# A change to a kernel

A Trainium2 kernel in Tile for eight cores. Each change is traced through the code before it is run; then its result is given, and at the end why.

## The inputs

From the reference program:

~~~python
D_MODEL = 1024
BATCH = 1
SEQ = 2048
DEPTH = 1
SSM_WIDTH = D_MODEL // 2
SSM_GROUP = 16
SSM_GROUPS = SSM_WIDTH // SSM_GROUP
SSM_STATE = 64
SB_HEAD_DIM = 64
SB_WIDTH = D_MODEL // 2
SB_HEADS = SB_WIDTH // SB_HEAD_DIM
MIX_WIDTH = SSM_WIDTH + SB_WIDTH
IN_WIDTH = SSM_WIDTH + 3 * SB_WIDTH
Q_BLOCK = 128
MEM_LEN = 256
XA_HEADS = 4
XA_HEAD_DIM = 128
XA_WIDTH = XA_HEADS * XA_HEAD_DIM
D_FF = 4 * D_MODEL
NORM_EPS = 1e-6
DT_MIN = 1e-3
DT_MAX = 1e-1
kernel_name = "hymba_s5_stickbreaking_block"
~~~

The reference program's inputs, by name, type and shape, before any split over the cores:

~~~text
x: bfloat16 [1, 2048, 1024]
mem: bfloat16 [1, 256, 1024]
g_mix: bfloat16 [1, 1024]
w_in: bfloat16 [1, 1024, 2048]
ssm_a_re: bfloat16 [1, 32, 64]
ssm_a_im: bfloat16 [1, 32, 64]
ssm_log_dt: bfloat16 [1, 32]
ssm_b_re: bfloat16 [1, 32, 64, 16]
ssm_b_im: bfloat16 [1, 32, 64, 16]
ssm_c_re: bfloat16 [1, 32, 16, 64]
ssm_c_im: bfloat16 [1, 32, 16, 64]
ssm_d: bfloat16 [1, 512]
ssm_w_glu: bfloat16 [1, 512, 512]
sb_g_q: bfloat16 [1, 64]
sb_g_k: bfloat16 [1, 64]
g_out_ssm: bfloat16 [1, 512]
g_out_sb: bfloat16 [1, 512]
w_out: bfloat16 [1, 1024, 1024]
g_xa: bfloat16 [1, 1024]
g_mem: bfloat16 [1, 1024]
xa_w_q: bfloat16 [1, 1024, 512]
xa_w_kv: bfloat16 [1, 1024, 1024]
xa_g_q: bfloat16 [1, 128]
xa_g_k: bfloat16 [1, 128]
xa_w_o: bfloat16 [1, 512, 1024]
g_mlp: bfloat16 [1, 1024]
w_up: bfloat16 [1, 1024, 4096]
w_down: bfloat16 [1, 4096, 1024]
~~~

## The kernel

This version passes the check below. Parts that the changes do not touch are left out, as marked.

~~~python
import numpy as np
import ml_dtypes
import concourse.bass as bass
from concourse import mybir
F32 = mybir.dt.float32
F16 = mybir.dt.float16
I32 = mybir.dt.int32
BF16 = mybir.dt.bfloat16
AF = mybir.ActivationFunctionType
OP = mybir.AluOpType
AX = mybir.AxisListType
P = 128
R = 8
GROUPS = [list(range(8))]
EPS = 1e-6
BSCALE = 32.0
MAGIC = 12582912.0
NRING = 19
TWO_PI = 6.283185307179586
def input_shard_spec():
    eight = ("core_a", "core_b", "hbm")
    return {
        "ssm_a_re": (None, eight, None),
        "ssm_a_im": (None, eight, None),
        "ssm_log_dt": (None, eight),
        "ssm_b_re": (None, eight, None, None),
        "ssm_b_im": (None, eight, None, None),
        "ssm_c_re": (None, eight, None, None),
        "ssm_c_im": (None, eight, None, None),
        "ssm_d": (None, eight),
    }
def bc(ap, n):
    return ap.unsqueeze(2).broadcast_to([ap.shape[0], ap.shape[1], n])
def kernel(tc, ins, outs):
    nc = tc.nc
    out = outs[0]
    V, A, G, T, S = nc.vector, nc.scalar, nc.gpsimd, nc.tensor, nc.sync
# ... lines 38 to 40 left out
    with es:
        sb = es.enter_context(tc.tile_pool(name="sb", bufs=1))
        wk = es.enter_context(tc.tile_pool(name="wk", bufs=2))
        ps = es.enter_context(tc.tile_pool(name="ps", bufs=2, space=bass.MemoryType.PSUM))
        es.enter_context(tc.manual_schedule())
        def big(name):
            return ps.tile([P, 2, 512], F32, name=name, tag="big", bufs=2)
        def ring(name):
            return sb.tile([P, 4096], BF16, name=name, tag="ring", bufs=NRING)
        def k2(name, shape=(P, 1024), dt=F16):
            return wk.tile(list(shape), dt, name=name, tag="k2", bufs=3)
        def k1(name, shape=(P, 512), dt=F16):
            return wk.tile(list(shape), dt, name=name, tag="k1", bufs=2)
        def bank(name, tag="s", dt=F32):
            return ps.tile([P, 512 if dt == F32 else 1024], dt, name=name, tag=tag, bufs=2)
# ... lines 56 to 61 left out
        NP_ = 17
        NPH = NP_ + 256
# ... lines 64 to 66 left out
        kidx_d = nc.inline_tensor(np.concatenate([np.tile(ks, (P, 1)), sgn], axis=1).astype(np.float32), "kidx")
        x_sb = [sb.tile([P, 1024], BF16, name=f"x{t}") for t in range(2)]
        for t in range(2):
            S.dma_start(x_sb[t][:], ins["x"][0, bass.ds(pid * P + 1024 * t, P), :])
        kc = sb.tile([P, 4 * P], BF16, name="kc")
        small = sb.tile([P, 2048], BF16, name="small", tag="y2")
        npos = [0]
        def tiny(rows, dt=BF16):
            npos[0] += P
            v = small[0:rows, npos[0] - P:npos[0]]
            return v if dt == BF16 else v.bitcast(dt)
        s5 = sb.tile([P, 2048], F32, name="s5", tag="x2t")
        pos = [0]
        def carve(shape, dt=F32):
            n = int(np.prod(shape))
            w = n if dt == F32 else (n + 1) // 2
            v = s5[:, pos[0]:pos[0] + w]
            pos[0] += w
            if dt != F32:
                v = v.bitcast(dt)[:, 0:n]
            if len(shape) == 2:
                v = v.rearrange("p (a b) -> p a b", a=shape[0])
            elif len(shape) == 3:
                v = v.rearrange("p (a b c) -> p a b c", a=shape[0], b=shape[1])
            return v
        gm, gst, gqs = tiny(8), tiny(26), tiny(2)
        ast, dsk, gso = tiny(8), tiny(1), tiny(8)
# ... lines 94 to 96 left out
        b_sb = carve([2, 4, 16], BF16)
        cst = carve([P], BF16)[0:64]
# ... lines 99 to 113 left out
        ident = kc[:, 0:P].bitcast(F16)
# ... lines 115 to 117 left out
        ORDER = (1, 0, 2, 3)
# ... lines 119 to 126 left out
        send1 = ring("send1")[:].bitcast(F16).rearrange("p (r t a i) -> p r t a i", r=8, t=2, a=2)
        memt = sb.tile([P, 2, 1024], BF16, name="memt", tag="yT")
# ... lines 129 to 137 left out
        spr = [ring(f"sp{i}")[:] for i in range(4)]
        ring_sp0 = spr[0]
        spb = [v.rearrange("p (u n) -> p u n", u=8) for v in spr]
        mg = sb.tile([P, 4096], BF16, name="mg", tag="mg")
# ... lines 142 to 146 left out
        def wo_src(c, hf):
            return ins["w_out"][0, 512 * hf:512 * hf + 512, c * 512:(c + 1) * 512].rearrange("(r p) n -> p r n", p=64)
# ... lines 149 to 156 left out
        tin = sb.tile([P, 16], F32, name="tin")
# ... lines 158 to 161 left out
        mhalf = sb.tile([P, 4], F32, name="mhalf")
        G.memset(mhalf[:], -0.5)
        def rpow(dst, src, scale, n, pool=True, scr=None, eps=EPS):
# ... lines 165 to 168 left out
            if scr is None:
                scr = [wk.tile([P, 4], F32, name=nm, tag=nm, bufs=1) for nm in ("nms", "nt")]
# ... lines 171 to 177 left out
        def sumsq(xt, h, ss, on_act):
            if on_act:
                A.activation(h, xt, AF.Square, accum_out=ss)
            else:
                V.tensor_tensor_reduce(h, xt, xt, 1.0, 0.0, OP.mult, OP.add, ss)
        def trans(h, name, gains, dst, tag):
            pt = ps.tile([P, 1024], F16, name="pt_" + name, tag=tag, bufs=2)
            for q in range(2):
                for k in range(4 * q, 4 * q + 4):
                    T.transpose(pt[:, k * P:(k + 1) * P], h[:, k * P:(k + 1) * P], ident)
                V.tensor_tensor(dst[:, 4 * q:4 * q + 4], pt[:, 512 * q:512 * q + 512].rearrange("p (k t) -> p k t", k=4),
                                bc(gains[:, 4 * q:4 * q + 4], P), OP.mult)
        def norm_T(xt, name, gains, dst, rs, tag="s"):
            h = k2("h")
            ss = wk.tile([P, 1], F32, name="ss", tag="ss", bufs=2)
            sumsq(xt, h[:], ss[:], True)
            rpow(rs, ss[:], 1.0 / 1024, 1)
            V.tensor_scalar(h[:], xt, rs, None, OP.mult)
            yield
            trans(h, name, gains, dst, tag)
            yield
        def scaled_T(t, name, gains, dst):
            h, junk = k2("h"), k2("junk")
            V.tensor_scalar(h[:], x2[t], rx[:, t:t + 1], None, OP.mult)
            ss = wk.tile([P, 1], F32, name="ss", tag="ss", bufs=2)
            A.activation(junk[:], x2[t], AF.Square, accum_out=ss[:])
            trans(h, name, gains, dst, "big")
            V.tensor_scalar(ss[:], ss[:], 1.0 / 1024, EPS, OP.mult, OP.add)
            return ss
        def run(*gens):
            gens = list(gens)
            while gens:
                for g_ in list(gens):
                    try:
                        next(g_)
                    except StopIteration:
                        gens.remove(g_)
        def take(g_, n):
            for _ in range(n):
                try:
                    next(g_)
                except StopIteration:
                    return
        def run2(main, n, other):
            for _ in other:
                take(main, n)
            for _ in main:
                pass
        def par(*gens):
            gens = list(gens)
            while gens:
                for g_ in list(gens):
                    try:
                        next(g_)
                    except StopIteration:
                        gens.remove(g_)
                yield
        def chain(*gens):
            for g_ in gens:
                yield from g_
        gm16, gq16, af = tiny(8, F16), tiny(2, F16), k1("af", (8, P), F32)[:]
        i32 = carve([8])[0:8]
        V.tensor_copy(gm16, gm)
        ptg0 = bank("ptg0", dt=F16, tag="o")
        T.transpose(ptg0[:, 0:8], gm16, ident[0:8, 0:8])
        gmT = sb.tile([P, 8], F32, name="gmT")
        V.tensor_copy(gmT[:], ptg0[:, 0:8])
        V.tensor_copy(i32, ident[0:8, 0:8])
        V.tensor_copy(gq16, gqs)
        V.tensor_copy(af, ast)
        hT = [sb.tile([P, 8, P], F16, name=f"hT{t}", tag=f"hT{t}") for t in range(2)]
        run(*[norm_T(x_sb[t][:], f"a{t}", gmT[:], hT[t][:], rx[:, t:t + 1]) for t in range(2)])
        V.tensor_tensor(rx2, rx, rx, OP.mult)
        V.tensor_scalar(ep2, rx2, EPS, None, OP.mult)
        pta = bank("pta", tag="o")
        T.transpose(pta[:, 0:8], af, i32)
        ptq0 = bank("ptq0", dt=F16, tag="o")
        T.transpose(ptq0[:, 0:2], gq16, ident[0:2, 0:2])
        gqk = sb.tile([P, 2], F32, name="gqk")
        lam, dt_, ld, rd = carve([2, 4]), carve([4]), carve([2, 4]), carve([4])
        mag = carve([4, NP_])
        ssc = carve([2, 4 * NP_]).rearrange("p a (g k) -> p a g k", g=4)
        ap_ = carve([2, 4 * NP_]).rearrange("p a (g k) -> p a g k", g=4)
        sxf = sxr[:].bitcast(F32)
        BAz = sxr[:, 0:2048].bitcast(F16).rearrange("p (g s n) -> p g s n", g=4, s=8)
        u1, u2 = (sxf[:, 1024 + 512 * i:1536 + 512 * i].rearrange("p (g s c) -> p g s c", g=4, s=8) for i in range(2))
        bb, bA = carve([2, 4, 16]), carve([2, 4, 16])
        t4 = carve([4, 16])
        sm = carve([6, 4])
        phf = ring_sp0.bitcast(F32)
        pf, pr_ = (phf[:, 1024 * i:1024 * i + 1024].rearrange("p (g c) -> p g c", g=4) for i in range(2))
        sinr, cosr = tab[:, 0], tab[:, 1]
        def pw(a, i, lo, n):
            return ap_[:, i, :, lo:lo + n].unsqueeze(3).broadcast_to([P, 4, n, 16])
        def rep(v, n):
            return v.unsqueeze(2).broadcast_to([P, 4, n, 16])
        def kb_(lo, n):
            return kidx[:, lo:lo + n].unsqueeze(1).broadcast_to([P, 4, n])
        def frac(f_, r_, lo, n):
            V.tensor_tensor(f_, kb_(lo, n), bc(ld[:, 1], n), OP.mult)
            V.tensor_scalar(r_, f_, MAGIC, MAGIC, OP.add, OP.subtract)
            V.tensor_tensor(f_, f_, r_, OP.subtract)
        def cosine(tc_):
            G.tensor_tensor(tc_, tc_, tc_, OP.mult)
            G.tensor_scalar(tc_, tc_, -2.0, 1.0, OP.mult, OP.add)
        G.memset(BAz, 0.0)
        c16t = carve([2, P], F16)[0:64]
        cf = spr[1].bitcast(F32)
        v1, v2 = (cf[:, 512 * i:512 * i + 512].rearrange("p (g s c) -> p g s c", g=4, s=8) for i in range(2))
        cA = cf[:, 1024:1152].rearrange("p (i g c) -> p i g c", i=2, g=4)
        t4c = cf[:, 1152:1216].rearrange("p (g c) -> p g c", g=4)
        CA = cf[:, 1280:1536].bitcast(F16).rearrange("p (g s c) -> p g s c", g=4, s=8)
        Bz = cf[:, 1536:1792].bitcast(F16).rearrange("p (g n) -> p g n", g=4)
        CAz = misc[:, 0:2048].bitcast(F16).rearrange("p (g s n) -> p g s n", g=4, s=8)
        G.memset(CAz, 0.0)
        G.memset(Bz, 0.0)
        def prep():
            V.tensor_copy(lam, pta[:, 0:8].rearrange("p (a g) -> p a g", a=2))
            A.activation(dt_, ldt, AF.Exp)
            V.tensor_tensor(ld, lam, dt_.unsqueeze(1).broadcast_to([P, 2, 4]), OP.mult)
            V.tensor_scalar(ld[:, 1], ld[:, 1], 1.0 / TWO_PI, None, OP.mult)
            V.tensor_tensor(mag, kb_(0, NP_), bc(ld[:, 0], NP_), OP.mult)
            V.tensor_scalar(rd, ld[:, 1], MAGIC, MAGIC, OP.add, OP.subtract)
            A.activation(mag, mag, AF.Exp)
            V.tensor_tensor(ld[:, 1], ld[:, 1], rd, OP.subtract)
            sfr = k1("sfr", (P, 2, 4, NP_), F32)
            frac(sfr[:, 0], sfr[:, 1], 0, NP_)
            A.activation(ssc[:, 0], sfr[:, 0], AF.Sin, scale=TWO_PI * (1 - 1e-7))
            A.activation(ssc[:, 1], sfr[:, 0], AF.Sin, scale=TWO_PI / 2)
            cosine(ssc[:, 1])
            V.tensor_copy(c16t[:, 0, 0:64], cst[:, 0:64])
            V.tensor_scalar(c16t[:, 0, 64:128], cst[:, 64:128], -1.0, None, OP.mult)
            V.tensor_scalar(c16t[:, 1, 0:64], cst[:, 64:128], -1.0, None, OP.mult)
            V.tensor_scalar(c16t[:, 1, 64:128], cst[:, 0:64], -1.0, None, OP.mult)
            V.tensor_copy(b_sb[64:128], b_sb[0:64])
            V.tensor_copy(gqk[:], ptq0[:, 0:2])
            V.tensor_tensor(gqk[:, 0:1], gqk[:, 0:1], gqk[:, 1:2], OP.mult)
            V.tensor_scalar(gqk[:, 0:1], gqk[:, 0:1], 64 ** -0.5, None, OP.mult)
            yield
            frac(pf, pr_, NP_, 256)
            A.activation(sinr, pf, AF.Sin, scale=kidx[:, NPH:NPH + 1])
            A.activation(cosr, pf, AF.Sin, scale=TWO_PI / 2)
            cosine(cosr)
            V.tensor_tensor(ap_[:, 0], mag, ssc[:, 1], OP.mult)
            V.tensor_tensor(ap_[:, 1], mag, ssc[:, 0], OP.mult)
            ptc = bank("ptc", dt=F16, tag="o")
            for i in range(2):
                T.transpose(ptc[:, i * 64:(i + 1) * 64], c16t[:, i], ident[0:64, 0:64])
            V.tensor_scalar(cA, ptc[:, 0:128].rearrange("p (i g c) -> p i g c", i=2, g=4),
                            1.0 / BSCALE, None, OP.mult)
            G.tensor_tensor(v1, rep(cA[:, 0], 8), pw(ap_, 0, 1, 8), OP.mult)
            G.tensor_tensor(v2, rep(cA[:, 1], 8), pw(ap_, 1, 1, 8), OP.mult)
            for g in range(4):
                G.tensor_tensor(CAz[:, g, :, 16 * g:16 * g + 16], v1[:, g], v2[:, g], OP.add)
            G.tensor_tensor(CA[:, :, 0, :], cA[:, 0], bc(ap_[:, 0, :, 0], 16), OP.mult)
            G.tensor_tensor(t4c, cA[:, 1], bc(ap_[:, 1, :, 0], 16), OP.mult)
            G.tensor_tensor(CA[:, :, 0, :], CA[:, :, 0, :], t4c, OP.add)
            G.tensor_tensor(CA[:, :, 1:8, :], v1[:, :, 0:7], v2[:, :, 0:7], OP.add)
            yield
            V.tensor_scalar(sm[:, 0], ap_[:, 0, :, 1], -1.0, None, OP.add)
            ai1 = ap_[:, 1, :, 1]
            V.tensor_tensor(sm[:, 1], lam[:, 0], lam[:, 0], OP.mult)
            V.tensor_tensor(sm[:, 2], lam[:, 1], lam[:, 1], OP.mult)
            V.tensor_tensor(sm[:, 1], sm[:, 1], sm[:, 2], OP.add)
            V.reciprocal(sm[:, 1], sm[:, 1])
            V.tensor_scalar(sm[:, 1], sm[:, 1], BSCALE, None, OP.mult)
            V.tensor_tensor(sm[:, 2], sm[:, 0], lam[:, 0], OP.mult)
            V.tensor_tensor(sm[:, 3], ai1, lam[:, 1], OP.mult)
            V.tensor_tensor(sm[:, 2], sm[:, 2], sm[:, 3], OP.add)
            V.tensor_tensor(sm[:, 4], sm[:, 2], sm[:, 1], OP.mult)
            V.tensor_tensor(sm[:, 2], ai1, lam[:, 0], OP.mult)
            V.tensor_tensor(sm[:, 3], sm[:, 0], lam[:, 1], OP.mult)
            V.tensor_tensor(sm[:, 2], sm[:, 2], sm[:, 3], OP.subtract)
            V.tensor_tensor(sm[:, 5], sm[:, 2], sm[:, 1], OP.mult)
            V.tensor_tensor(bb[:, 0], b_sb[:, 0], bc(sm[:, 4], 16), OP.mult)
            V.tensor_tensor(t4, b_sb[:, 1], bc(sm[:, 5], 16), OP.mult)
            V.tensor_tensor(bb[:, 0], bb[:, 0], t4, OP.subtract)
            V.tensor_tensor(bb[:, 1], b_sb[:, 1], bc(sm[:, 4], 16), OP.mult)
            V.tensor_tensor(t4, b_sb[:, 0], bc(sm[:, 5], 16), OP.mult)
            V.tensor_tensor(bb[:, 1], bb[:, 1], t4, OP.add)
            V.tensor_copy(bA[0:64, 0], bb[0:64, 0])
            V.tensor_scalar(bA[0:64, 1], bb[0:64, 1], -1.0, None, OP.mult)
            V.tensor_copy(bA[64:128, 0], bb[64:128, 1])
            V.tensor_copy(bA[64:128, 1], bb[64:128, 0])
            yield
            V.tensor_tensor(u1, rep(bA[:, 0], 8), pw(ap_, 0, 9, 8), OP.mult)
            V.tensor_tensor(u2, rep(bA[:, 1], 8), pw(ap_, 1, 9, 8), OP.mult)
            for g in range(4):
                V.tensor_tensor(BAz[:, g, :, 16 * g:16 * g + 16], u1[:, g], u2[:, g], OP.add)
            yield
        SLOT = {1: 0, 2: 2, 3: 3, 0: 1}
        def send_blocks(ab):
            for t in range(2):
                pt = bank("ptx", dt=F16)
                for h in range(8):
                    T.transpose(pt[:, h * P:(h + 1) * P],
                                pnt[:, t, h, 2 * ab:2 * ab + 2, :].rearrange("p a d -> p (a d)"), ident)
                pv = pt[:].rearrange("p (h t) -> p h t", h=8)
                if ab == 1:
                    V.tensor_scalar(send1[0:64, :, t, 1], pv[0:64], gqk[0:64, 0:1], None, OP.mult)
                    A.copy(send1[64:128, :, t, 1], pv[64:128])
                else:
                    A.copy(send1[0:64, :, t, 0], pv[0:64])
                    V.tensor_copy(send1[64:128, :, t, 0, :].rearrange("p h (s c) -> p h c s", s=8),
                                  pv[64:128].rearrange("p h (c s) -> p h c s", s=8))
        prp = prep()
        def proj(j):
            if j == 0:
                pj = [bank(f"pj0{t}", tag="o")[:] for t in range(2)]
            else:
                pjb = big(f"pj{j}")
                pj = [pjb[:, t] for t in range(2)]
            for t in range(2):
                for k in range(8):
                    T.matmul(pj[t], lhsT=hT[t][:, k], rhs=w_in[j][:, k], start=(k == 0), stop=(k == 7))
            src = [v.rearrange("p (h d) -> p h d", h=8) for v in pj]
            dst = pnt[:, :, :, SLOT[j], :]
            if j in (1, 2):
                s8 = wk.tile([P, 16], F32, name="s8", tag="s8", bufs=2)
                for t in range(2):
                    sq = k2("sq", (P, 8, 64), F32)
                    A.activation(sq[:], src[t], AF.Square)
                    V.tensor_reduce(s8[:, 8 * t:8 * t + 8], sq[:], AX.X, OP.add)
                rpow(s8[:], s8[:], 1.0 / 64, 16, False, scr16)
                yield
                for t in range(2):
                    V.tensor_tensor(dst[:, t], src[t], bc(s8[:, 8 * t:8 * t + 8], 64), OP.mult)
            else:
                A.copy(dst[:, 0], src[0])
                V.tensor_copy(dst[:, 1], src[1])
            yield
        q_, u_, k_, v_ = (proj(j) for j in ORDER)
        take(prp, 1)
        take(q_, 1)
        take(u_, 1)
        take(prp, 1)
        take(q_, 1)
        take(k_, 1)
        send_blocks(0)
        take(prp, 1)
        g16 = tiny(26, F16)
        V.tensor_copy(g16, gst)
        ptg = bank("ptg", dt=F16, tag="o")
        T.transpose(ptg[:, 0:26], g16, ident[0:26, 0:26])
        gT = sb.tile([P, 26], F32, name="gT")
        V.tensor_copy(gT[:], ptg[:, 0:26])
        V.tensor_tensor(gqk[:, 1:2], gT[:, 24:25], gT[:, 25:26], OP.mult)
        V.tensor_scalar(gqk[:, 1:2], gqk[:, 1:2], 128 ** -0.5, None, OP.mult)
        memT = [sb.tile([P, 8, P], F16, name=f"memT{t}", tag=f"hT{t}") for t in range(2)]
        mrs = wk.tile([P, 2], F32, name="mrs", tag="rs", bufs=2)
        mg_ = [norm_T(memt[:, t], f"m{t}", gT[:, 8:16], memT[t][:], mrs[:, t:t + 1]) for t in range(2)]
        for g_ in mg_:
            take(g_, 1)
        take(v_, 1)
        take(k_, 1)
        send_blocks(1)
        run(prp)
        for g_ in mg_:
            take(g_, 1)
        r1 = sb.tile([P, R, 2, 2, P], F16, name="r1", tag="r1")
        with tc.collective(replica_groups=GROUPS, shared_outs=[r1[:]], sems=1) as cc:
            (recv,) = cc.sems
            inc = cc.remote_dma_broadcast_einops(
                r1[:].rearrange("p r t a i -> p r (t a i)"),
                send1[:].rearrange("p r t a i -> p r (t a i)"),
                remote_sem=recv, rearrange="R p S f -> S p R f")
            cc.wait_inc(recv, inc, acquire=[r1[:]])
        go16 = tiny(8, F16)
        V.tensor_copy(go16, gso)
        ptg3 = bank("ptg3", dt=F16, tag="o")
        T.transpose(ptg3[:, 0:8], go16, ident[0:8, 0:8])
        goT = sb.tile([P, 8], F32, name="goT")
        V.tensor_scalar(goT[0:64], ptg3[0:64, 0:8], 0.5, None, OP.mult)
        V.tensor_copy(goT[64:128], ptg3[64:128, 0:8])
        for g in range(4):
            V.tensor_copy(Bz[:, g].rearrange("p (h n) -> p h n", h=2)[:, :, 16 * g:16 * g + 16],
                          BAz[:, g, 7, 16 * g:16 * g + 16].unsqueeze(1).broadcast_to([P, 2, 16]))
        pK = ps.tile([P, 8, 64], F32, name="pK", tag="s", bufs=2)
        for g in range(4):
            T.matmul(pK[:, :, 16 * g:16 * g + 16], lhsT=Bz[:, g], rhs=CA[:, g], start=True, stop=True)
        Kt = carve([8, 64], F16)
        d16 = tiny(1, F16)
        V.tensor_copy(d16, dsk)
        ptd = bank("ptd", dt=F16, tag="o")
        T.transpose(ptd[:, 0:1], d16, ident[0:1, 0:1])
        dT = carve([1])
        V.tensor_copy(dT, ptd[:, 0:1])
        V.memset(Kt[64:128, 0], 0.0)
        V.tensor_copy(Kt[0:64, 1:8], pK[0:64, 1:8])
        V.tensor_copy(Kt[64:128, 2:8], pK[64:128, 1:7])
        for h in range(2):
            V.scalar_tensor_tensor(Kt[64 * h:64 * h + 64, h], ident[64 * h:64 * h + 64, 64 * h:64 * h + 64],
                                   dT[64 * h:64 * h + 64], pK[64 * h:64 * h + 64, 0], OP.mult, OP.add)
        Min = sb.tile([P, 4, 4, P], F16, name="Min", tag="y2")
        for hb in range(2):
            ptm = bank("ptm", dt=F16)
            for i in range(8):
                g, m = 2 * hb + i // 4, i % 4
                T.transpose(ptm[:, i * P:(i + 1) * P], BAz[:, g, 2 * m:2 * m + 2].rearrange("p s n -> p (s n)"), ident)
            A.copy(Min[:, 2 * hb:2 * hb + 2], ptm[:].rearrange("p (g m n) -> p g m n", g=2, m=4))
        kxT = sb.tile([P, 4, 256], F16, name="kxT")
        vx = sb.tile([P, 2, 512], F16, name="vx")
        def mem_kv():
            kns = []
            for t in range(2):
                pk = [bank(f"pk{t}", tag="s"), bank(f"pv{t}", tag="o")]
                for c in range(2):
                    for k in range(8):
                        T.matmul(pk[c][:], lhsT=memT[t][:, k], rhs=wkv[c][:, k], start=(k == 0), stop=(k == 7))
                A.copy(vx[:, t], pk[1][:])
                src = pk[0][:].rearrange("p (h d) -> p h d", h=4)
                sq = k2("sqk", (P, 4, P), F32)
                A.activation(sq[:], src, AF.Square)
                s8 = wk.tile([P, 4], F32, name="s4", tag="s4", bufs=2)
                V.tensor_reduce(s8[:], sq[:], AX.X, OP.add)
                rpow(s8[:], s8[:], 1.0 / 128, 4, False)
                kn = k1("kn", (P, 4, P))
                V.tensor_tensor(kn[:], src, bc(s8[:], P), OP.mult)
                kns.append(kn)
                yield
            pt = bank("ptk", dt=F16, tag="o")
            for t in range(2):
                for h in range(4):
                    T.transpose(pt[:, (4 * t + h) * P:(4 * t + h + 1) * P], kns[t][:, h], ident)
            V.tensor_scalar(kxT[:].rearrange("p h (t m) -> p t h m", t=2), pt[:].rearrange("p (t h m) -> p t h m", t=2, h=4),
                            gqk[:, 1:2], None, OP.mult)
            yield
        kvg = mem_kv()
        take(kvg, 2)
        wup, wdn = [], []
        def load_mlp(n_up, n_dn):
            while len(wup) < n_up:
                b = len(wup)
                wup.append(ring(f"wup{b}")[:].rearrange("p (k n) -> p k n", k=8))
                S.dma_start(wup[b], wup_d[b])
            while len(wdn) < n_dn:
                b = len(wdn)
                wdn.append(ring(f"wdn{b}")[:].rearrange("p (f n) -> p f n", f=4))
                S.dma_start(wdn[b], wdn_d[b])
        def gate(ap):
            S.dma_start(scrap, ap)
# ... lines 519 to 525 left out
        def kblk(b):
            return r1[0:64, b % 8, b // 8, 1, :]
        def qblk(c, lo):
            r0 = (4 * c) % 8
            return r1[0:64, r0 + lo:r0 + 4, c // 2, 0, :]
        def spu(c, kb, n=1):
            u = (0, 4, 12, 24)[c] + kb
            u %= 32
            if n == 1:
                return spb[u // 8][:, u % 8]
            return spb[u // 8][:, u % 8:u % 8 + n]
        def soft(c):
            for i in (3, 2, 1, 0):
                kb = 4 * c + i
                pz = big("pz")
                w = 512 - P * i
                T.matmul(pz[:, 0, P * i:512], lhsT=kblk(kb), rhs=qblk(c, i), start=True, stop=True)
                T.matmul(pz[:, 0, P * i:P * i + P], lhsT=ident, rhs=negm, start=False, stop=True,
                         skip_group_check=True)
                A.activation(spu(c, kb)[:, P * i:512], pz[:, 0, P * i:512], AF.Softplus)
                yield
            for kb in range(4 * c - 1, -1, -2):
                pz = big("pz")
                for e in range(2):
                    T.matmul(pz[:, e], lhsT=kblk(kb - 1 + e), rhs=qblk(c, 0), start=True, stop=True)
                A.activation(spu(c, kb - 1, 2), pz[:], AF.Softplus)
                yield
        dvn = misc[:, 3072:4096].bitcast(F16).rearrange("p (b d) -> p b d", b=16)
        def attend(pair):
            st = {c: (bank(f"pS{c}"), bank(f"po{c}", tag="o")) for c in pair}
            late = {}
            def finish(c):
                if c not in late:
                    return
                kb, lo, pr, first = late.pop(c)
                pS, po = st[c]
                if kb > 0:
                    T.matmul(pS[:, lo:512], lhsT=triB, rhs=spu(c, kb)[:, lo:512],
                             start=False, stop=True, skip_group_check=True)
                T.matmul(po[64:128, lo:512], lhsT=dvn[:, kb], rhs=pr[:, lo:512],
                         start=first, stop=True, skip_group_check=True)
            for step in range(4 * pair[1] + 4):
                for c in pair:
# ... lines 569 to 577 left out
                    pr = wk.tile([P, 512], F16, name="pr", tag="pr", bufs=2)
# ... lines 579 to 585 left out
            for c in pair:
                t, r0 = c // 2, (4 * c) % 8
                pov = st[c][1][64:128, :].rearrange("p (r i) -> p r i", r=4)
                dst = yT[64:128, r0:r0 + 4, t, :]
                V.tensor_tensor(dst[:, :, 1:P], pov[:, :, 1:P], vT[:, r0:r0 + 4, t, 0:P - 1], OP.add)
                if r0:
                    V.tensor_tensor(dst[:, :, 0], pov[:, :, 0], vT[:, r0 - 1:r0 + 3, t, P - 1], OP.add)
                else:
                    V.tensor_tensor(dst[:, 1:4, 0], pov[:, 1:4, 0], vT[:, 0:3, t, P - 1], OP.add)
                    if t == 0:
                        V.tensor_copy(dst[:, 0:1, 0], pov[:, 0:1, 0])
                    else:
                        V.tensor_tensor(dst[:, 0:1, 0], pov[:, 0:1, 0], vT[:, 7:8, 0, P - 1], OP.add)
                yield
        X = sxf.rearrange("p (a g c) -> p a g c", a=2, g=4)
        Xr, X2 = X[:, 0], X[:, 1]
        U2 = sb.tile([P, 4, 256], F16, name="U2", tag="hT0")
# ... lines 603 to 608 left out
        for t in range(2):
            V.tensor_tensor(dv[:, t, :, 1:P], vT[:, :, t, 0:P - 1], vT[:, :, t, 1:P], OP.subtract)
            V.tensor_tensor(dv[:, t, 1:8, 0], vT[:, 0:7, t, P - 1], vT[:, 1:8, t, 0], OP.subtract)
        V.tensor_scalar(dv[:, 0, 0:1, 0], vT[:, 0:1, 0, 0], -1.0, None, OP.mult)
        V.tensor_tensor(dv[:, 1, 0:1, 0], vT[:, 7:8, 0, P - 1], vT[:, 0:1, 1, 0], OP.subtract)
        Sp = misc[:, 2048:3072].bitcast(F16).rearrange("p (g c) -> p g c", g=4)
        def s5_states():
            V.memset(Sp[:, :, 0:1], 0.0)
            for h in range(2):
                px = bank(f"px{h}")
                pxv = px[:].rearrange("p (b c) -> p b c", b=2)
                gs = slice(2 * h, 2 * h + 2)
                for g in range(2):
                    for m in range(4):
                        T.matmul(pxv[:, g], lhsT=Min[:, 2 * h + g, m], rhs=U2[:, m], start=(m == 0), stop=(m == 3))
                    yield
                V.tensor_tensor(Xr[:, gs], pxv, cosr[:, gs], OP.mult)
# ... lines 626 to 628 left out
                for g in range(2 * h, 2 * h + 2):
                    V.tensor_tensor_scan(Xr[:, g], mag[:, g, 8:9].broadcast_to([P, 256]), Xr[:, g], 0.0, OP.mult, OP.add)
                V.tensor_tensor(X2[0:64, gs], Xr[64:128, gs], sinr[64:128, gs], OP.mult)
                V.tensor_tensor(X2[64:128, gs], Xr[0:64, gs], sinr[0:64, gs], OP.mult)
                V.tensor_tensor(Xr[:, gs], Xr[:, gs], cosr[:, gs], OP.mult)
                V.tensor_tensor(Sp[:, gs, 1:256], Xr[:, gs, 0:255], X2[:, gs, 0:255], OP.subtract)
        sgen = chain(soft(0), soft(1), soft(2))
        take(sgen, 3)
        for _ in s5_states():
            take(sgen, 1)
        take(sgen, 3)
        run(kvg)
        ptv = bank("ptv", dt=F16, tag="o")
        for b in range(16):
            T.transpose(ptv[:, b * 64:(b + 1) * 64], dvT[64:128, b * P:(b + 1) * P], ident[64:128, 64:128])
        V.tensor_copy(dvn, ptv[:].rearrange("p (b d) -> p b d", b=16))
        run(sgen)
        yT = sb.tile([P, R, 2, P], F16, name="yT", tag="yT")
        pys = {}
        def s5_out():
            for q in range(2):
                py = big(f"py{q}")
                pys[q] = pyv = py[:].rearrange("p a (b c) -> p (a b) c", b=2)
                for s4 in range(4):
                    sp_ = q * 4 + s4
                    for m in range(sp_ // 2 + 1):
                        T.matmul(pyv[0:64, s4], lhsT=Kt[:, sp_ - 2 * m], rhs=U2[:, m], start=(m == 0), stop=False)
                    for g in range(4):
                        T.matmul(pyv[0:64, s4], lhsT=CAz[:, g, sp_], rhs=Sp[:, g], start=False, stop=(g == 3))
                    yield
        at = attend((0, 1))
        take(at, 4)
        for _ in s5_out():
            take(at, 1)
        run(at)
        for q in range(2):
# ... lines 665 to 668 left out
        y2 = sb.tile([P, R, 2, P], F16, name="y2", tag="y2")
        def exchange(dst, src):
            with tc.collective(replica_groups=GROUPS, shared_outs=[dst], sems=1) as cc:
                (recv,) = cc.sems
                inc = cc.remote_dma_broadcast_einops(dst, src, remote_sem=recv, rearrange="R p S f -> S p R f")
                cc.wait_inc(recv, inc, acquire=[dst])
        exchange(y2[64:128, :, 0, :], yT[64:128, :, 0, :])
        exchange(y2[0:64].rearrange("p r t i -> p r (t i)"), yT[0:64].rearrange("p r t i -> p r (t i)"))
        V.memset(ones, 1.0)
        x2t = sb.tile([P, 2, 1024], F32, name="x2t", tag="x2t")
        x2 = [x2t[:, t] for t in range(2)]
        def mixer_half(t, hf, yv, add_to, tag):
            lo = 64 * hf
            ysq, yw = k2("ysq", (P, 8, P)), k2("yw", (P, 8, P))
            V.tensor_tensor(yw[lo:lo + 64], yv, bc(goT[lo:lo + 64, :], P), OP.mult)
            V.tensor_tensor(ysq[lo:lo + 64], yv, yv, OP.mult)
            yield
            pa = big("pa")
            for c in range(2):
                for r in range(R):
                    T.matmul(pa[:, c], lhsT=yw[lo:lo + 64, r], rhs=wo[c][lo:lo + 64, r],
                             start=(r == 0), stop=(r == R - 1))
                if c == 0:
                    yield
            pst = big("pst") if tag == "big" else bank("pst", tag=tag)
            pv = pst[:, 0, 0:1] if tag == "big" else pst[:, 0:1]
            for r in range(R):
                T.matmul(pv, lhsT=ysq[lo:lo + 64, r], rhs=ones[lo:lo + 64, 0:1], start=(r == 0), stop=(r == R - 1))
# ... lines 697 to 700 left out
        def glu(t):
# ... lines 702 to 709 left out
            pt = ps.tile([P, 1024], F16, name="ptgl", tag="big", bufs=2)
# ... lines 711 to 715 left out
        def xattn(t, pool):
            h2T = sb.tile([P, 8, P], F16, name=f"h2T{t}", tag=f"hT{t}")
# ... lines 718 to 726 left out
            s8 = wk.tile([P, 4], F32, name="s4q", tag="s4", bufs=2)
# ... lines 728 to 733 left out
            pt = ps.tile([P, 1024], F16, name="ptq", tag="big", bufs=2)
# ... lines 735 to 743 left out
            mx = wk.tile([P, 4], F32, name="mx", tag="mx", bufs=2)
            V.tensor_reduce(mx[:], scv, AX.X, OP.max, negate=True)
            pe = k2("pe", (P, 4, 256))
            sm4 = wk.tile([P, 4], F32, name="sm4", tag="sm4", bufs=2)
# ... lines 748 to 755 left out
            pt = ps.tile([P, 1024], F16, name="ptp", tag="big", bufs=2)
# ... lines 757 to 779 left out
        def mlp_norm(t):
            h3T = sb.tile([P, 8, P], F16, name=f"h3T{t}", tag=f"hT{t}")
            act[t] = (sb.tile([P, 32, P], BF16, name=f"act{t}", tag=("r1", "mg")[t]), h3T)
            ss = scaled_T(t, f"f{t}", gT[:, 16:24], h3T)
            V.tensor_scalar(ss[:], ss[:], rx2[:, t:t + 1], None, OP.mult)
            V.reciprocal(cm[:, t:t + 1], ss[:])
            yield
        def mlp_up(t, act_ok):
            a, h3T = act[t]
            for fq in range(8):
                pu = ps.tile([P, 4, P], F32, name="pu", tag="o", bufs=2)
# ... lines 791 to 802 left out
        def mlp_down(t):
            a, _ = act[t]
            for c in range(2):
# ... lines 806 to 811 left out
                of = wk.tile([P, 512], BF16, name="of", tag="pr", bufs=2)
# ... lines 813 to 855 left out
~~~

## The check

Each version is built for the chip and then run in the instruction-level simulator with its race detector on. The run must end, and the outputs must be finite and agree with the reference within bounds. A version can fail by a data race, a semaphore race, a deadlock, NaN or inf, wrong values, a read of memory that it has not written, or a refusal by the build. The simulator fills memory that was never written with NaN and refuses most reads of bytes that still belong to an earlier tile. Tile gives a tile its slot at its first write; tiles of one tag take their slots in the order in which the code first writes them, while other ready work may be reordered; a deadlock over slots is found when the kernel is built.

## Change 1, to the kernel above

~~~diff
--- before.py
+++ after.py
@@ -273,16 +273,16 @@
             return v.unsqueeze(2).broadcast_to([P, 4, n, 16])
         def kb_(lo, n):
             return kidx[:, lo:lo + n].unsqueeze(1).broadcast_to([P, 4, n])
-        def frac(f_, r_, lo, n):
-            V.tensor_tensor(f_, kb_(lo, n), bc(ld[:, 1], n), OP.mult)
-            V.tensor_scalar(r_, f_, MAGIC, MAGIC, OP.add, OP.subtract)
-            V.tensor_tensor(f_, f_, r_, OP.subtract)
+        def frac(E, f_, r_, lo, n):
+            E.tensor_tensor(f_, kb_(lo, n), bc(ld[:, 1], n), OP.mult)
+            E.tensor_scalar(r_, f_, MAGIC, MAGIC, OP.add, OP.subtract)
+            E.tensor_tensor(f_, f_, r_, OP.subtract)
         def cosine(tc_):
             G.tensor_tensor(tc_, tc_, tc_, OP.mult)
             G.tensor_scalar(tc_, tc_, -2.0, 1.0, OP.mult, OP.add)
         G.memset(BAz, 0.0)
         c16t = carve([2, P], F16)[0:64]
-        cf = spr[1].bitcast(F32)
+        cf = spr[3].bitcast(F32)
         v1, v2 = (cf[:, 512 * i:512 * i + 512].rearrange("p (g s c) -> p g s c", g=4, s=8) for i in range(2))
         cA = cf[:, 1024:1152].rearrange("p (i g c) -> p i g c", i=2, g=4)
         t4c = cf[:, 1152:1216].rearrange("p (g c) -> p g c", g=4)
@@ -294,76 +294,66 @@
         def prep():
             V.tensor_copy(lam, pta[:, 0:8].rearrange("p (a g) -> p a g", a=2))
             A.activation(dt_, ldt, AF.Exp)
-            V.tensor_tensor(ld, lam, dt_.unsqueeze(1).broadcast_to([P, 2, 4]), OP.mult)
-            V.tensor_scalar(ld[:, 1], ld[:, 1], 1.0 / TWO_PI, None, OP.mult)
-            V.tensor_tensor(mag, kb_(0, NP_), bc(ld[:, 0], NP_), OP.mult)
-            V.tensor_scalar(rd, ld[:, 1], MAGIC, MAGIC, OP.add, OP.subtract)
+            G.tensor_tensor(ld, lam, dt_.unsqueeze(1).broadcast_to([P, 2, 4]), OP.mult)
+            G.tensor_scalar(ld[:, 1], ld[:, 1], 1.0 / TWO_PI, None, OP.mult)
+            G.tensor_tensor(mag, kb_(0, NP_), bc(ld[:, 0], NP_), OP.mult)
+            G.tensor_scalar(rd, ld[:, 1], MAGIC, MAGIC, OP.add, OP.subtract)
             A.activation(mag, mag, AF.Exp)
-            V.tensor_tensor(ld[:, 1], ld[:, 1], rd, OP.subtract)
+            G.tensor_tensor(ld[:, 1], ld[:, 1], rd, OP.subtract)
             sfr = k1("sfr", (P, 2, 4, NP_), F32)
-            frac(sfr[:, 0], sfr[:, 1], 0, NP_)
+            frac(G, sfr[:, 0], sfr[:, 1], 0, NP_)
             A.activation(ssc[:, 0], sfr[:, 0], AF.Sin, scale=TWO_PI * (1 - 1e-7))
             A.activation(ssc[:, 1], sfr[:, 0], AF.Sin, scale=TWO_PI / 2)
             cosine(ssc[:, 1])
-            V.tensor_copy(c16t[:, 0, 0:64], cst[:, 0:64])
-            V.tensor_scalar(c16t[:, 0, 64:128], cst[:, 64:128], -1.0, None, OP.mult)
-            V.tensor_scalar(c16t[:, 1, 0:64], cst[:, 64:128], -1.0, None, OP.mult)
-            V.tensor_scalar(c16t[:, 1, 64:128], cst[:, 0:64], -1.0, None, OP.mult)
-            V.tensor_copy(b_sb[64:128], b_sb[0:64])
+            G.tensor_copy(c16t[:, 0, 0:64], cst[:, 0:64])
+            G.tensor_scalar(c16t[:, 0, 64:128], cst[:, 64:128], -1.0, None, OP.mult)
+            G.tensor_scalar(c16t[:, 1, 0:64], cst[:, 64:128], -1.0, None, OP.mult)
+            G.tensor_scalar(c16t[:, 1, 64:128], cst[:, 0:64], -1.0, None, OP.mult)
+            G.tensor_copy(b_sb[64:128], b_sb[0:64])
             V.tensor_copy(gqk[:], ptq0[:, 0:2])
-            V.tensor_tensor(gqk[:, 0:1], gqk[:, 0:1], gqk[:, 1:2], OP.mult)
-            V.tensor_scalar(gqk[:, 0:1], gqk[:, 0:1], 64 ** -0.5, None, OP.mult)
-            yield
-            frac(pf, pr_, NP_, 256)
+            G.tensor_tensor(gqk[:, 0:1], gqk[:, 0:1], gqk[:, 1:2], OP.mult)
+            G.tensor_scalar(gqk[:, 0:1], gqk[:, 0:1], 64 ** -0.5, None, OP.mult)
+            yield
+            frac(V, pf, pr_, NP_, 256)
             A.activation(sinr, pf, AF.Sin, scale=kidx[:, NPH:NPH + 1])
             A.activation(cosr, pf, AF.Sin, scale=TWO_PI / 2)
             cosine(cosr)
-            V.tensor_tensor(ap_[:, 0], mag, ssc[:, 1], OP.mult)
-            V.tensor_tensor(ap_[:, 1], mag, ssc[:, 0], OP.mult)
-            ptc = bank("ptc", dt=F16, tag="o")
-            for i in range(2):
-                T.transpose(ptc[:, i * 64:(i + 1) * 64], c16t[:, i], ident[0:64, 0:64])
-            V.tensor_scalar(cA, ptc[:, 0:128].rearrange("p (i g c) -> p i g c", i=2, g=4),
-                            1.0 / BSCALE, None, OP.mult)
-            G.tensor_tensor(v1, rep(cA[:, 0], 8), pw(ap_, 0, 1, 8), OP.mult)
-            G.tensor_tensor(v2, rep(cA[:, 1], 8), pw(ap_, 1, 1, 8), OP.mult)
-            for g in range(4):
-                G.tensor_tensor(CAz[:, g, :, 16 * g:16 * g + 16], v1[:, g], v2[:, g], OP.add)
-            G.tensor_tensor(CA[:, :, 0, :], cA[:, 0], bc(ap_[:, 0, :, 0], 16), OP.mult)
-            G.tensor_tensor(t4c, cA[:, 1], bc(ap_[:, 1, :, 0], 16), OP.mult)
-            G.tensor_tensor(CA[:, :, 0, :], CA[:, :, 0, :], t4c, OP.add)
-            G.tensor_tensor(CA[:, :, 1:8, :], v1[:, :, 0:7], v2[:, :, 0:7], OP.add)
-            yield
-            V.tensor_scalar(sm[:, 0], ap_[:, 0, :, 1], -1.0, None, OP.add)
+            G.tensor_tensor(ap_[:, 0], mag, ssc[:, 1], OP.mult)
+            G.tensor_tensor(ap_[:, 1], mag, ssc[:, 0], OP.mult)
+            yield
+            G.tensor_scalar(sm[:, 0], ap_[:, 0, :, 1], -1.0, None, OP.add)
             ai1 = ap_[:, 1, :, 1]
-            V.tensor_tensor(sm[:, 1], lam[:, 0], lam[:, 0], OP.mult)
-            V.tensor_tensor(sm[:, 2], lam[:, 1], lam[:, 1], OP.mult)
-            V.tensor_tensor(sm[:, 1], sm[:, 1], sm[:, 2], OP.add)
+            G.tensor_tensor(sm[:, 1], lam[:, 0], lam[:, 0], OP.mult)
+            G.tensor_tensor(sm[:, 2], lam[:, 1], lam[:, 1], OP.mult)
+            G.tensor_tensor(sm[:, 1], sm[:, 1], sm[:, 2], OP.add)
             V.reciprocal(sm[:, 1], sm[:, 1])
-            V.tensor_scalar(sm[:, 1], sm[:, 1], BSCALE, None, OP.mult)
-            V.tensor_tensor(sm[:, 2], sm[:, 0], lam[:, 0], OP.mult)
-            V.tensor_tensor(sm[:, 3], ai1, lam[:, 1], OP.mult)
-            V.tensor_tensor(sm[:, 2], sm[:, 2], sm[:, 3], OP.add)
-            V.tensor_tensor(sm[:, 4], sm[:, 2], sm[:, 1], OP.mult)
-            V.tensor_tensor(sm[:, 2], ai1, lam[:, 0], OP.mult)
-            V.tensor_tensor(sm[:, 3], sm[:, 0], lam[:, 1], OP.mult)
-            V.tensor_tensor(sm[:, 2], sm[:, 2], sm[:, 3], OP.subtract)
-            V.tensor_tensor(sm[:, 5], sm[:, 2], sm[:, 1], OP.mult)
-            V.tensor_tensor(bb[:, 0], b_sb[:, 0], bc(sm[:, 4], 16), OP.mult)
-            V.tensor_tensor(t4, b_sb[:, 1], bc(sm[:, 5], 16), OP.mult)
-            V.tensor_tensor(bb[:, 0], bb[:, 0], t4, OP.subtract)
-            V.tensor_tensor(bb[:, 1], b_sb[:, 1], bc(sm[:, 4], 16), OP.mult)
-            V.tensor_tensor(t4, b_sb[:, 0], bc(sm[:, 5], 16), OP.mult)
-            V.tensor_tensor(bb[:, 1], bb[:, 1], t4, OP.add)
-            V.tensor_copy(bA[0:64, 0], bb[0:64, 0])
-            V.tensor_scalar(bA[0:64, 1], bb[0:64, 1], -1.0, None, OP.mult)
-            V.tensor_copy(bA[64:128, 0], bb[64:128, 1])
-            V.tensor_copy(bA[64:128, 1], bb[64:128, 0])
+            G.tensor_scalar(sm[:, 1], sm[:, 1], BSCALE, None, OP.mult)
+            G.tensor_tensor(sm[:, 2], sm[:, 0], lam[:, 0], OP.mult)
+            G.tensor_tensor(sm[:, 3], ai1, lam[:, 1], OP.mult)
+            G.tensor_tensor(sm[:, 2], sm[:, 2], sm[:, 3], OP.add)
+            G.tensor_tensor(sm[:, 4], sm[:, 2], sm[:, 1], OP.mult)
+            G.tensor_tensor(sm[:, 2], ai1, lam[:, 0], OP.mult)
+            G.tensor_tensor(sm[:, 3], sm[:, 0], lam[:, 1], OP.mult)
+            G.tensor_tensor(sm[:, 2], sm[:, 2], sm[:, 3], OP.subtract)
+            G.tensor_tensor(sm[:, 5], sm[:, 2], sm[:, 1], OP.mult)
+            G.tensor_tensor(bb[:, 0], b_sb[:, 0], bc(sm[:, 4], 16), OP.mult)
+            G.tensor_tensor(t4, b_sb[:, 1], bc(sm[:, 5], 16), OP.mult)
+            G.tensor_tensor(bb[:, 0], bb[:, 0], t4, OP.subtract)
+            G.tensor_tensor(bb[:, 1], b_sb[:, 1], bc(sm[:, 4], 16), OP.mult)
+            G.tensor_tensor(t4, b_sb[:, 0], bc(sm[:, 5], 16), OP.mult)
+            G.tensor_tensor(bb[:, 1], bb[:, 1], t4, OP.add)
+            G.tensor_copy(bA[0:64, 0], bb[0:64, 0])
+            G.tensor_scalar(bA[0:64, 1], bb[0:64, 1], -1.0, None, OP.mult)
+            G.tensor_copy(bA[64:128, 0], bb[64:128, 1])
+            G.tensor_copy(bA[64:128, 1], bb[64:128, 0])
             yield
             V.tensor_tensor(u1, rep(bA[:, 0], 8), pw(ap_, 0, 9, 8), OP.mult)
             V.tensor_tensor(u2, rep(bA[:, 1], 8), pw(ap_, 1, 9, 8), OP.mult)
             for g in range(4):
                 V.tensor_tensor(BAz[:, g, :, 16 * g:16 * g + 16], u1[:, g], u2[:, g], OP.add)
+            for g in range(4):
+                V.tensor_copy(Bz[:, g].rearrange("p (h n) -> p h n", h=2)[:, :, 16 * g:16 * g + 16],
+                              BAz[:, g, 7, 16 * g:16 * g + 16].unsqueeze(1).broadcast_to([P, 2, 16]))
             yield
         SLOT = {1: 0, 2: 2, 3: 3, 0: 1}
         def send_blocks(ab):
@@ -377,9 +367,9 @@
                     V.tensor_scalar(send1[0:64, :, t, 1], pv[0:64], gqk[0:64, 0:1], None, OP.mult)
                     A.copy(send1[64:128, :, t, 1], pv[64:128])
                 else:
-                    A.copy(send1[0:64, :, t, 0], pv[0:64])
-                    V.tensor_copy(send1[64:128, :, t, 0, :].rearrange("p h (s c) -> p h c s", s=8),
-                                  pv[64:128].rearrange("p h (c s) -> p h c s", s=8))
+                    V.tensor_copy(send1[0:64, :, t, 0], pv[0:64])
+                    A.copy(send1[64:128, :, t, 0, :].rearrange("p h (s c) -> p h c s", s=8),
+                           pv[64:128].rearrange("p h (c s) -> p h c s", s=8))
         prp = prep()
         def proj(j):
             if j == 0:
@@ -404,8 +394,22 @@
                     V.tensor_tensor(dst[:, t], src[t], bc(s8[:, 8 * t:8 * t + 8], 64), OP.mult)
             else:
                 A.copy(dst[:, 0], src[0])
-                V.tensor_copy(dst[:, 1], src[1])
-            yield
+                A.copy(dst[:, 1], src[1])
+            yield
+        def c_side():
+            ptc = bank("ptc", dt=F16, tag="o")
+            for i in range(2):
+                T.transpose(ptc[:, i * 64:(i + 1) * 64], c16t[:, i], ident[0:64, 0:64])
+            V.tensor_scalar(cA, ptc[:, 0:128].rearrange("p (i g c) -> p i g c", i=2, g=4),
+                            1.0 / BSCALE, None, OP.mult)
+            G.tensor_tensor(v1, rep(cA[:, 0], 8), pw(ap_, 0, 1, 8), OP.mult)
+            G.tensor_tensor(v2, rep(cA[:, 1], 8), pw(ap_, 1, 1, 8), OP.mult)
+            for g in range(4):
+                G.tensor_tensor(CAz[:, g, :, 16 * g:16 * g + 16], v1[:, g], v2[:, g], OP.add)
+            G.tensor_tensor(CA[:, :, 0, :], cA[:, 0], bc(ap_[:, 0, :, 0], 16), OP.mult)
+            G.tensor_tensor(t4c, cA[:, 1], bc(ap_[:, 1, :, 0], 16), OP.mult)
+            G.tensor_tensor(CA[:, :, 0, :], CA[:, :, 0, :], t4c, OP.add)
+            G.tensor_tensor(CA[:, :, 1:8, :], v1[:, :, 0:7], v2[:, :, 0:7], OP.add)
         q_, u_, k_, v_ = (proj(j) for j in ORDER)
         take(prp, 1)
         take(q_, 1)
@@ -413,8 +417,10 @@
         take(prp, 1)
         take(q_, 1)
         take(k_, 1)
+        take(prp, 1)
         send_blocks(0)
-        take(prp, 1)
+        take(k_, 1)
+        take(v_, 1)
         g16 = tiny(26, F16)
         V.tensor_copy(g16, gst)
         ptg = bank("ptg", dt=F16, tag="o")
@@ -428,8 +434,6 @@
         mg_ = [norm_T(memt[:, t], f"m{t}", gT[:, 8:16], memT[t][:], mrs[:, t:t + 1]) for t in range(2)]
         for g_ in mg_:
             take(g_, 1)
-        take(v_, 1)
-        take(k_, 1)
         send_blocks(1)
         run(prp)
         for g_ in mg_:
@@ -442,39 +446,6 @@
                 send1[:].rearrange("p r t a i -> p r (t a i)"),
                 remote_sem=recv, rearrange="R p S f -> S p R f")
             cc.wait_inc(recv, inc, acquire=[r1[:]])
-        go16 = tiny(8, F16)
-        V.tensor_copy(go16, gso)
-        ptg3 = bank("ptg3", dt=F16, tag="o")
-        T.transpose(ptg3[:, 0:8], go16, ident[0:8, 0:8])
-        goT = sb.tile([P, 8], F32, name="goT")
-        V.tensor_scalar(goT[0:64], ptg3[0:64, 0:8], 0.5, None, OP.mult)
-        V.tensor_copy(goT[64:128], ptg3[64:128, 0:8])
-        for g in range(4):
-            V.tensor_copy(Bz[:, g].rearrange("p (h n) -> p h n", h=2)[:, :, 16 * g:16 * g + 16],
-                          BAz[:, g, 7, 16 * g:16 * g + 16].unsqueeze(1).broadcast_to([P, 2, 16]))
-        pK = ps.tile([P, 8, 64], F32, name="pK", tag="s", bufs=2)
-        for g in range(4):
-            T.matmul(pK[:, :, 16 * g:16 * g + 16], lhsT=Bz[:, g], rhs=CA[:, g], start=True, stop=True)
-        Kt = carve([8, 64], F16)
-        d16 = tiny(1, F16)
-        V.tensor_copy(d16, dsk)
-        ptd = bank("ptd", dt=F16, tag="o")
-        T.transpose(ptd[:, 0:1], d16, ident[0:1, 0:1])
-        dT = carve([1])
-        V.tensor_copy(dT, ptd[:, 0:1])
-        V.memset(Kt[64:128, 0], 0.0)
-        V.tensor_copy(Kt[0:64, 1:8], pK[0:64, 1:8])
-        V.tensor_copy(Kt[64:128, 2:8], pK[64:128, 1:7])
-        for h in range(2):
-            V.scalar_tensor_tensor(Kt[64 * h:64 * h + 64, h], ident[64 * h:64 * h + 64, 64 * h:64 * h + 64],
-                                   dT[64 * h:64 * h + 64], pK[64 * h:64 * h + 64, 0], OP.mult, OP.add)
-        Min = sb.tile([P, 4, 4, P], F16, name="Min", tag="y2")
-        for hb in range(2):
-            ptm = bank("ptm", dt=F16)
-            for i in range(8):
-                g, m = 2 * hb + i // 4, i % 4
-                T.transpose(ptm[:, i * P:(i + 1) * P], BAz[:, g, 2 * m:2 * m + 2].rearrange("p s n -> p (s n)"), ident)
-            A.copy(Min[:, 2 * hb:2 * hb + 2], ptm[:].rearrange("p (g m n) -> p g m n", g=2, m=4))
         kxT = sb.tile([P, 4, 256], F16, name="kxT")
         vx = sb.tile([P, 2, 512], F16, name="vx")
         def mem_kv():
@@ -502,8 +473,40 @@
             V.tensor_scalar(kxT[:].rearrange("p h (t m) -> p t h m", t=2), pt[:].rearrange("p (t h m) -> p t h m", t=2, h=4),
                             gqk[:, 1:2], None, OP.mult)
             yield
+        go16 = tiny(8, F16)
+        V.tensor_copy(go16, gso)
+        ptg3 = bank("ptg3", dt=F16, tag="o")
+        T.transpose(ptg3[:, 0:8], go16, ident[0:8, 0:8])
+        goT = sb.tile([P, 8], F32, name="goT")
+        V.tensor_scalar(goT[0:64], ptg3[0:64, 0:8], 0.5, None, OP.mult)
+        V.tensor_copy(goT[64:128], ptg3[64:128, 0:8])
+        d16 = tiny(1, F16)
+        V.tensor_copy(d16, dsk)
+        ptd = bank("ptd", dt=F16, tag="o")
+        T.transpose(ptd[:, 0:1], d16, ident[0:1, 0:1])
+        dT = carve([1])
+        V.tensor_copy(dT, ptd[:, 0:1])
         kvg = mem_kv()
         take(kvg, 2)
+        Min = sb.tile([P, 4, 4, P], F16, name="Min", tag="y2")
+        for hb in range(2):
+            ptm = bank("ptm", dt=F16)
+            for i in range(8):
+                g, m = 2 * hb + i // 4, i % 4
+                T.transpose(ptm[:, i * P:(i + 1) * P], BAz[:, g, 2 * m:2 * m + 2].rearrange("p s n -> p (s n)"), ident)
+            A.copy(Min[:, 2 * hb:2 * hb + 2], ptm[:].rearrange("p (g m n) -> p g m n", g=2, m=4))
+        c_side()
+        Kt = carve([8, 64], F16)
+        def lag_kernels():
+            pK = ps.tile([P, 8, 64], F32, name="pK", tag="o", bufs=2)
+            for g in range(4):
+                T.matmul(pK[:, :, 16 * g:16 * g + 16], lhsT=Bz[:, g], rhs=CA[:, g], start=True, stop=True)
+            V.memset(Kt[64:128, 0], 0.0)
+            V.tensor_copy(Kt[0:64, 1:8], pK[0:64, 1:8])
+            V.tensor_copy(Kt[64:128, 2:8], pK[64:128, 1:7])
+            for h in range(2):
+                V.scalar_tensor_tensor(Kt[64 * h:64 * h + 64, h], ident[64 * h:64 * h + 64, 64 * h:64 * h + 64],
+                                       dT[64 * h:64 * h + 64], pK[64 * h:64 * h + 64, 0], OP.mult, OP.add)
         wup, wdn = [], []
         def load_mlp(n_up, n_dn):
             while len(wup) < n_up:
@@ -638,6 +641,7 @@
             take(sgen, 1)
         take(sgen, 3)
         run(kvg)
+        lag_kernels()
         ptv = bank("ptv", dt=F16, tag="o")
         for b in range(16):
             T.transpose(ptv[:, b * 64:(b + 1) * 64], dvT[64:128, b * P:(b + 1) * P], ident[64:128, 64:128])
~~~

### Trace

1. The hunks, in order.
- `frac` takes an engine argument. `cf` moves from `spr[1]` to `spr[3]` (tag `ring`), carrying `v1`, `v2`, `cA`, `t4c`, `CA` and `Bz`.
- `prep`: most small Vector operations become Pool operations. The C part leaves stage 2, and the `Bz` copies join the last stage.
- `send_blocks(0)` swaps its Vector and Scalar copies. `proj` for j=0,3 makes both copies on Scalar.
- `c_side()` is new (`ptc`, tag `o`).
- The takes of `prp`, `k_` and `v_` move.
- The `go16`, `d16`, `Min` and `Kt` blocks move. `pK` changes tag from `s` to `o` and sits in `lag_kernels()`, called after `run(kvg)`.

2. Does any Pool operation reach PSUM? `lam` is filled by `V.tensor_copy(lam, pta...)`, and `gqk` by `V.tensor_copy(gqk[:], ptq0...)`. `cA` is filled from `ptc` by `V.tensor_scalar`. The Pool operands `ld`, `mag`, `rd`, `sfr`, `c16t`, `sm`, `bb`, `t4`, `bA` and `ap_` are carves of `s5`, or the SBUF tile `sfr`. Inputs `b_sb` and `cst` are carves too. The Trainium skill's GPSIMD page forbids Pool access to PSUM; no new operand breaks that.

3. `G.tensor_copy(b_sb[64:128], b_sb[0:64])` moves data by 64 partitions on Pool. That page also warns that consecutive Pool instructions are no barrier between Q7 cores. The next Pool reader of `b_sb` is in stage 3 (`G.tensor_tensor(bb[:, 0], b_sb[:, 0], ...)`), behind many instructions, and distance alone orders nothing. The read-after-write is on one declared tile, however, so the tracked dependency gets its semaphore. The other new Pool operations keep input and output on the same partitions, for example `bA[64:128, 0]` from `bb[64:128, 1]`. Whether a Pool copy may start its two operands on different partitions, the Trainium skill does not say; this stays a residual risk.

4. Stage counts of `prep`: yields follow stage 1 (lam to gqk), stage 2 (sin, cos, `ap_`), stage 3 (sm, bb, bA) and stage 4 (`u1`, BAz, Bz). Three `take(prp, 1)` calls run 1 to 3, and `run(prp)` runs 4. `Bz` is zeroed by `G.memset(Bz, 0.0)` before `prep` and filled in stage 4 after the BAz additions. `c_side()` comes later and needs `c16t` (stage 1) and `ap_` (stage 2): both are written. `sm` reads `ap_` after stage 2 has filled it.

5. Projection order: `ORDER = (1, 0, 2, 3)`. `u_` and both takes of `q_` precede `send_blocks(0)`, which reads slots 0 and 1; `SLOT` gives j=1→0 and j=0→1. Then `take(k_, 1)` and `take(v_, 1)` write slots 2 and 3 before `send_blocks(1)`. On tag `big`, pj1 and pj2 hold the two slots; pj1's last readers are in the second take of `q_`, so pj3 gets its slot. `memT` reuses `hT0`/`hT1` in the second take of `mg_`, after the last projection matmul.

6. PSUM tag `o`, two slots, in write order: ptg0, pta, ptq0, pj00, pj01, ptg, ptg3, ptd, pv0, pv1, ptc, ptk, pK, ptv, then `po`. Readers of pta and ptq0 are in stage 1, before `u_` writes. Each later tile's readers are issued before the tile two places on: ptd's `dT` copy comes before `kvg`; pv0 and pv1 are copied into `vx` before `ptc`; ptk is read inside `run(kvg)`; pK is read within `lag_kernels`. Tag `s` loses pK; `ptm` follows `pk`, whose readers are inside the two takes. No slot cycle shows.

7. Tag `y2` has one slot, shared by `small`, `Min` and later `y2`. `Min`'s first write must follow every read of `small`. `go16`, `d16` and their transposes now precede `take(kvg, 2)`, hence `Min`. `dT` and `Kt` are in `s5`, so `lag_kernels` reads nothing from `small`. `tiny` positions number 11 of 16. The order of `carve([1])` and `carve([8, 64], F16)` is exchanged; the sum, 1+256 words, is unchanged.

8. Does softplus overwrite `CA` or `Bz` in `spr[3]` before pK is built? By `u = (0, 4, 12, 24)[c] + kb`: c=0 gives 0..3, c=1 gives 4..11, c=2 gives 12..23, so tiles 0, 1 and 2. c=3 gives 24..39, taken modulo 32, so tile 3 and then tile 0. `sgen` chains 0, 1 and 2 only. The old home `spr[1]` would have been hit at u=11, the first step of `soft(1)`; `spr[3]` stays clear. `soft(3)` has no printed call here; its writes would come after `lag_kernels` unless lines left out say otherwise, and the tracked write-after-read would hold them.

9. Ring slots: formerly `spr[1]` was written early, `spr[2]` in `soft(2)` and `spr[3]` in `soft(3)`. Now `spr[3]` is early, `spr[1]` in `soft(1)`, and `spr[2]` unchanged. The early count is the same, and one slot is claimed sooner. `send1` ends at the collective, `w_in` at the projections, `wkv` in `take(kvg, 2)`. So the passing order likely needed the same four slots without a release in between. Some load lines are left out and are not guessed at.

10. `sxr` aliasing: `Xr` in `s5_states` overwrites BAz. `Min` reads BAz before `s5_states`, and `Bz` was copied from `BAz[:, g, 7]` in stage 4, so pK no longer needs BAz. The delay of `lag_kernels` past `s5_states` therefore costs nothing there. `CAz` lies in `misc[:, 0:2048]`; `Sp` and `dvn` use 2048 onward, disjoint.

11. pK: four matmuls with `start=True` on disjoint columns of one bank. Each clears bits, not data (the Trainium skill's PSUM page), and none accumulates afterward, so all 512 columns keep their values. `Kt`: rows 0:64 index 0 come from h=0 and 1..7 from the copy; rows 64:128 index 0 is the memset, 1 comes from h=1, and 2..7 from the copy. All are written before `s5_out` reads them.

12. Values: `frac` on Pool rounds with MAGIC exactly as on Vector if both compute in fp32; `cosine` already used two-operation Pool `tensor_scalar`. `send_blocks(0)` copies the same elements with the engines swapped; Scalar may read PSUM and write strided SBUF. `gqk[:, 0:1]` multiplies by the old column 1 before `gT` overwrites that column; that write-after-read across Pool and Vector is tracked.

13. Weighing: no certain fault was found. The riskiest new access is the late read of `CA` and `Bz` by `lag_kernels`, closed by `spu`'s table, which keeps `soft(0..2)` out of `spb[3]`. Residual doubts are the Pool partition shift and unseen ring users. The forecast is a pass.

Verdict before the run: it passes the check (chance of passing: 77 in 100).

### Result

The version passed the check.

## Why change 1 passed

A near version produced NaN or inf:

~~~text
concourse.bass_interp.WorkerFailure: Worker process crashed during simulation: 1 (exit code 1), 2 (exit code 1), 3 (exit code 1), 4 (exit code 1), 5 (exit code 1), 6 (exit code 1), 7 (exit code 1), 8 (exit code 1)
Worker 1 raised bass_rust.NonfiniteError: sxr_148 has 80 nan elements, 1.953125%
(The other workers' errors are in this exception's `raised`, and on stderr.)
~~~

From that version to this one:

~~~diff
--- before.py
+++ after.py
@@ -283,5 +283,5 @@
         G.memset(BAz, 0.0)
         c16t = carve([2, P], F16)[0:64]
-        cf = spr[1].bitcast(F32)
+        cf = spr[3].bitcast(F32)
         v1, v2 = (cf[:, 512 * i:512 * i + 512].rearrange("p (g s c) -> p g s c", g=4, s=8) for i in range(2))
         cA = cf[:, 1024:1152].rearrange("p (i g c) -> p i g c", i=2, g=4)
@@ -352,4 +352,7 @@
             for g in range(4):
                 V.tensor_tensor(BAz[:, g, :, 16 * g:16 * g + 16], u1[:, g], u2[:, g], OP.add)
+            for g in range(4):
+                V.tensor_copy(Bz[:, g].rearrange("p (h n) -> p h n", h=2)[:, :, 16 * g:16 * g + 16],
+                              BAz[:, g, 7, 16 * g:16 * g + 16].unsqueeze(1).broadcast_to([P, 2, 16]))
             yield
         SLOT = {1: 0, 2: 2, 3: 3, 0: 1}
@@ -496,7 +499,4 @@
         Kt = carve([8, 64], F16)
         def lag_kernels():
-            for g in range(4):
-                V.tensor_copy(Bz[:, g].rearrange("p (h n) -> p h n", h=2)[:, :, 16 * g:16 * g + 16],
-                              BAz[:, g, 7, 16 * g:16 * g + 16].unsqueeze(1).broadcast_to([P, 2, 16]))
             pK = ps.tile([P, 8, 64], F32, name="pK", tag="o", bufs=2)
             for g in range(4):
~~~

The easiest thing to break is the lifetime of `BAz`. It is `sxr[:, 0:2048]` viewed as F16, and the same bytes are the 1024 F32 words of `Xr`. `s5_states` writes `Xr`, and `lag_kernels()` is called after that loop and `run(kvg)`.

In this version the `Bz` copies sit in the last stage of `prep()`, so `run(prp)` issues them before any state is written. `pK` then needs only `Bz` and `CA`. In the earlier passing kernel the same copies stood after the collective and the `goT` lines, also ahead of `s5_states`.

The near version had them inside `lag_kernels`. The read was legal by slot, since `sxr` is still one tile, but it took F32 state words as F16. The message fits: `[P, 2, 16]` is 4096 elements, 80 of them are 1.953125%, and the broadcast repeats 40 distinct values. Of 2048 distinct F16 values per group, 1024 are low mantissa halves, and about one in 32 of those would be a NaN or inf pattern.

The deciding rule, code order on shared bytes, comes from the code. The `cf` move is not what the message shows: ten `sgen` steps finish `soft(0)` and `soft(1)`, whose `u` of 8 to 11 reach only `v1` and `v2` in the old `spr[1]`.

The trace in hindsight. The forecast was right. Step 10 decided it: `Xr` overwrites BAz, and "`Bz` was copied from `BAz[:, g, 7]` in stage 4", which is exactly what the near version lacked. The hit at `u=11` in step 8 lands in `v2` of the old home, not in the `CA` or `Bz` that the step asked about. Step 13 names `CA` and `Bz` in `spr[3]` as the riskiest access, but the run points to BAz, so its ranking missed where the near version broke; `lag_kernels()` also precedes `run(sgen)`, an order that step 8 did not count. Step 9 rested on left-out loads and on a guess that four ring slots were needed without a release. The pass settles the ring order, at the build, and for the simulator the Pool copy from partitions 0 to 64 that step 3 left open; on a chip the copy is not run.

To carry over. When a block is deferred past a phase that reuses a buffer under another view and dtype, list each buffer the block still reads and, where that phase overwrites its bytes, check that they are copied out before that phase's first write.
